# A change to a kernel

A Trainium2 kernel in Tile. Each change is traced through the code before it is run; then its result is given, and at the end why.

## The inputs

From the reference program:

~~~python
D_MODEL = 1024
BATCH = 1
SEQ = 2048
DEPTH = 1
PLE_DIM = 256
EXPAND = 2
D_MIX = EXPAND * D_MODEL
GLA_WIDTH = D_MIX // 2
GLA_HEADS = 4
GLA_KEY_WIDTH = GLA_WIDTH // 2
GLA_HEAD_K = GLA_KEY_WIDTH // GLA_HEADS
GLA_HEAD_V = GLA_WIDTH // GLA_HEADS
GLA_GATE_RANK = 16
GLA_GATE_NORMALIZER = 16.0
GLA_CHUNK = 64
SSD_WIDTH = D_MIX - GLA_WIDTH
SSD_HEAD_DIM = 64
SSD_HEADS = SSD_WIDTH // SSD_HEAD_DIM
SSD_GROUPS = 2
SSD_HEADS_PER_GROUP = SSD_HEADS // SSD_GROUPS
SSD_STATE = 128
SSD_CONV = 4
SSD_CHUNK = 64
SSD_CONV_DIM = SSD_WIDTH + 2 * SSD_GROUPS * SSD_STATE
EPS = 1e-6
SPLIT_SIZES = (GLA_KEY_WIDTH, GLA_KEY_WIDTH, GLA_WIDTH, GLA_WIDTH, GLA_GATE_RANK, SSD_WIDTH, SSD_CONV_DIM, SSD_HEADS)
D_IN_PROJ = sum(SPLIT_SIZES)
kernel_name = 'hymba_gla_ssd_hybrid_block'
_first_inputs = setup_inputs
_narrow_inputs = setup_inputs
~~~

The reference program's inputs, by name, type and shape:

~~~text
x: float32 [1, 2048, 1024]
p: float32 [1, 1, 2048, 256]
norm_w: float32 [1, 1024]
w_in: float32 [1, 1024, 5664]
gla_gate_up: float32 [1, 16, 512]
gla_gate_b: float32 [1, 512]
gla_norm_w: float32 [1, 256]
conv_w: float32 [1, 4, 1536]
conv_b: float32 [1, 1536]
dt_bias: float32 [1, 16]
a_log: float32 [1, 16]
d_skip: float32 [1, 16]
ssd_norm_w: float32 [1, 1024]
w_out: float32 [1, 2048, 1024]
w_pe: float32 [1, 256, 1024]
w_pe_gate: float32 [1, 1024, 1024]
pe_norm_w: float32 [1, 1024]
final_norm_w: float32 [1024]
~~~

## The kernel

This version passes the check below. Parts that the changes do not touch are left out, as marked.

~~~python
from contextlib import ExitStack
import concourse.bass as bass
from concourse import mybir
from concourse._compat import with_exitstack
F32 = mybir.dt.float32
F32R = mybir.dt.float32r
BF16 = mybir.dt.bfloat16
I32 = mybir.dt.int32
AF = mybir.ActivationFunctionType
ALU = mybir.AluOpType
PSUM = bass.MemoryType.PSUM
DRAM = bass.MemoryType.DRAM
P = 128
D = 1024
KT = D // P
TB = 512
NT = TB // P
EPS = 1e-6
GH = 4
SCALE_K = P ** -0.5
C_NW, C_PW, C_FW, C_SW, C_GW, C_D, C_CW, C_CB, C_DTB, C_AL = 0, 8, 16, 24, 32, 34, 42, 90, 102, 118
C_N = 134
M_ID, M_TRI, M_ONE, M_N = 0, 128, 256, 384
SB = {"tmp": 4, "wraw": 2, "whi": 4, "wlo": 4, "rb": 1, "urb": 1, "v": 1, "amh": 1, "bc": 2, "sg": 1, "qm": 2, "km": 2, "kn": 1, "st": 2,
      "bt": 1, "ctl": 1, "xs": 1, "cb": 1, "bn": 1, "xd": 2, "xh": 1, "ec": 1, "em": 3, "sq": 1, "lrT": 1}
T_B, T_C, T_XS, T_Z, T_Q, T_K = 0, 2, 4, 12, 20, 24
@with_exitstack
def hybrid_kernel(ctx, tc, x_nat, x_t, p_t, w_t, w_n0, w_n, w_o, w_g, w_p, prm, gup, cst, out):
    nc = tc.nc
    mm = nc.tensor.matmul
    act = nc.scalar.activation
    tt = nc.vector.tensor_tensor
    stt = nc.vector.scalar_tensor_tensor
    NB = x_t.shape[0]
    const = ctx.enter_context(tc.tile_pool(name="const", bufs=1))
    state = ctx.enter_context(tc.tile_pool(name="state", bufs=1))
    big = ctx.enter_context(tc.tile_pool(name="big", bufs=1))
    wp = ctx.enter_context(tc.tile_pool(name="wp", bufs=2))
    sb = ctx.enter_context(tc.tile_pool(name="sb", bufs=2))
    sm = ctx.enter_context(tc.tile_pool(name="sm", bufs=2))
    psd = ctx.enter_context(tc.tile_pool(name="psd", bufs=4, space=PSUM))
    pss = ctx.enter_context(tc.tile_pool(name="pss", bufs=4, space=PSUM))
    dr = ctx.enter_context(tc.tile_pool(name="dr", bufs=2, space=DRAM))
    cf = const.tile([P, M_N], F32, name="cf")
    pr = const.tile([P, C_N], F32, name="pr")
    nc.sync.dma_start(out=pr, in_=prm)
    ht0 = big.tile([P, KT, TB], F32, name="ht", tag="ht")
    raw0 = wp.tile([P, 1152], F32, name="wraw", tag="wraw", bufs=SB["wraw"])
    nc.sync.dma_start(out=ht0[:, 0, :], in_=x_t[0, :, 0, :])
    nc.sync.dma_start(out=raw0[:, 0:576], in_=w_n0[0, :, 0:576])
    nc.sync.dma_start(out=ht0[:, 1, :], in_=x_t[0, :, 1, :])
    nc.sync.dma_start(out=ht0[:, 2, :], in_=x_t[0, :, 2, :])
    nc.sync.dma_start(out=raw0[:, 576:1152], in_=w_n0[0, :, 576:1152])
    nc.sync.dma_start(out=ht0[:, 3, :], in_=x_t[0, :, 3, :])
    ident = cf[:, M_ID:M_ID + P]
    tri = cf[:, M_TRI:M_TRI + P]
    ones = cf[:, M_ONE:M_ONE + P]
    rst = const.tile([P, TB], BF16, name="rst")
    maski = const.tile([P, P], I32, name="maski")
    eps1 = const.tile([P, 1], F32, name="eps1")
    nc.vector.memset(eps1, EPS)
    eps4 = const.tile([P, 1], F32, name="eps4")
    nc.vector.memset(eps4, 4.0 * EPS)
    aneg = const.tile([P, 16], F32, name="aneg")
    act(out=aneg[:, 0:1], in_=eps1, func=AF.Exp)
    hcw = const.tile([P, 60], F32, name="hcw")
    hgw = const.tile([P, 2], F32, name="hgw")
    gst = const.tile([P, 512], F32R, name="gst")
    def late_consts():
        nc.gpsimd.memset(rst, 1.0)
        nc.gpsimd.memset(rst.rearrange("p (a b) -> p a b", b=P)[:, :, 0:1], 0.0)
        nc.vector.tensor_copy(out=maski, in_=tri)
        nc.vector.tensor_scalar_mul(out=hcw, in0=pr[:, C_CW:C_CW + 60], scalar1=0.5)
        nc.vector.tensor_scalar_mul(out=hgw, in0=pr[:, C_GW:C_GW + 2], scalar1=0.5)
        graw = sb.tile([P, 512], F32, name="graw", tag="tmp", bufs=SB["tmp"])
        nc.sync.dma_start(out=graw, in_=gup)
        nc.scalar.copy(out=gst, in_=graw)
        for r in (32, 96):
            tt(out=gst[r:r + 32], in0=graw[r:r + 32], in1=gst[r:r + 32].bitcast(F32), op=ALU.subtract)
    def first_loads():
        for k in range(4, KT):
            nc.sync.dma_start(out=ht0[:, k, :], in_=x_t[0, :, k, :])
    halo = state.tile([P, 12, 3], F32, name="halo")
    gT = []
    for h in range(GH):
        t = state.tile([P, 256], F32, name=f"gT{h}")
        nc.gpsimd.memset(t, 0.0)
        gT.append(t)
    sS = []
    for g in range(2):
        t = state.tile([P, 512], F32, name=f"sS{g}")
        nc.gpsimd.memset(t, 0.0)
        sS.append(t)
    gD = []
    for h in range(GH):
        t = sm.tile([P, NT + 1], F32, name="gD", tag=f"gD{h}", bufs=2)
        nc.gpsimd.memset(t, 0.0)
        gD.append(t)
    LAST_TAGS = {KT - 4: ("qm", "km", "qm", "km"), KT - 3: ("em", "em", "em", "amh")}
    plan = []
    for b in range(NB):
        def natural(src):
            plan.extend((src[i], 1152 if src is w_n0 else 1024, None) for i in range(2))
        def tseq(lst, tags=None):
            plan.extend((s, 1024, tags) for s in lst)
        def oseq(q):
            plan.extend((w_o[q, i], 1024, None) for i in range(4))
        natural(w_n0)
        if b == 0:
            natural(w_n[0])
        tseq([w_t[T_B], w_t[T_C]] + [w_t[T_XS + i] for i in range(2)])
        if b:
            natural(w_n[0])
        tseq([w_t[T_XS + i] for i in range(2, 4)])
        tseq([w_t[T_Q], w_t[T_K], w_t[T_Q + 1], w_t[T_K + 1]])
        tseq([w_t[T_Z + i] for i in range(4)])
        natural(w_n[1])
        natural(w_n[2])
        tseq([w_t[T_B + 1], w_t[T_C + 1]])
        oseq(2)
        tseq([w_t[T_XS + 4 + i] for i in range(2)])
        natural(w_n[3])
        tseq([w_t[T_XS + 4 + i] for i in range(2, 4)])
        natural(w_n[4])
        tseq([w_t[T_Q + 2], w_t[T_K + 2]])
        oseq(0)
        natural(w_n[5])
        natural(w_n[6])
        tseq([w_t[T_Q + 3], w_t[T_K + 3]])
        tseq([w_t[T_Z + 4 + i] for i in range(4)])
        oseq(1)
        oseq(3)
        for i in range(8):
            if i % 4 == 0:
                tseq([w_p[i // 4]])
            tseq([w_g[i]], LAST_TAGS.get(i) if b == NB - 1 else None)
    ready = []
    cursor = [0]
    def prep_w(raw=None):
        if cursor[0] == len(plan):
            return
        src, n, tags = plan[cursor[0]]
        cursor[0] += 1
        if raw is None:
            raw = wp.tile([P, n], F32, name="wraw", tag="wraw", bufs=SB["wraw"])
            nc.sync.dma_start(out=raw, in_=src)
        res = []
        hn = n // 2
        for i in range(2):
            pool, th, tl = (sb, tags[2 * i], tags[2 * i + 1]) if tags else (wp, "whi", "wlo")
            hi = pool.tile([P, hn], F32R, name="whi", tag=th, bufs=SB[th])
            lo = pool.tile([P, hn], F32R, name="wlo", tag=tl, bufs=SB[tl])
            s = raw[:, i * hn:(i + 1) * hn]
            nc.scalar.copy(out=hi, in_=s)
            tt(out=lo, in0=s, in1=hi.bitcast(F32), op=ALU.subtract)
            res.append((hi, lo))
        ready.append(res)
    def take_w():
        while len(ready) < 2 and cursor[0] < len(plan):
            prep_w()
        return ready.pop(0)
    side = []
    def step():
        for g in list(side):
            try:
                next(g)
            except StopIteration:
                side.remove(g)
    def drain(g):
        while g in side:
            step()
    def dense_t(rhi, rlo, n=TB, wt=None):
        ps = psd.tile([P, TB], F32, name="psd")[:, 0:n]
        wt = wt or take_w()
        for i in range(2):
            hi, lo = wt[i]
            for kk in range(4):
                k = 4 * i + kk
                sl = slice(kk * P, (kk + 1) * P)
                mm(out=ps, lhsT=hi[:, sl], rhs=rhi(k), start=(k == 0), stop=False)
                mm(out=ps, lhsT=hi[:, sl], rhs=rlo(k), start=False, stop=False)
                mm(out=ps, lhsT=lo[:, sl], rhs=rhi(k), start=False, stop=(k == KT - 1))
        return ps
    def dense_n(n, ug):
        per = 2 if n == 256 else 1
        banks = [psd.tile([P, TB], F32, name="psd") for _ in range(NT // per)]
        outs = [banks[t // per][:, (t % per) * n:(t % per + 1) * n] for t in range(NT)]
        for i in range(2):
            wt = take_w()
            for t in range(NT):
                for kk in range(4):
                    k = 4 * i + kk
                    hi, lo = wt[kk // 2]
                    sl = slice((kk % 2) * n, (kk % 2 + 1) * n)
                    ts = slice(t * P, (t + 1) * P)
                    first = k == 0 and t % per == 0
                    last = k == KT - 1
                    mm(out=outs[t], lhsT=ug(0, k)[:, ts], rhs=hi[:, sl], start=first, stop=False,
                       skip_group_check=True)
                    mm(out=outs[t], lhsT=ug(0, k)[:, ts], rhs=lo[:, sl], start=False, stop=False,
                       skip_group_check=True)
                    mm(out=outs[t], lhsT=ug(1, k)[:, ts], rhs=hi[:, sl], start=False, stop=last,
                       skip_group_check=True)
            if i == 0:
                step()
        return banks, outs
    def rsqrt_tiny(s, n, scale, eps):
        ms = sm.tile([P, n], F32, name="ms", tag="ms")
        nc.vector.tensor_scalar(out=ms, in0=s, scalar1=scale, scalar2=eps, op0=ALU.mult, op1=ALU.add)
        y = sm.tile([P, n], F32, name="yy", tag="yy")
        sh = sm.tile([P, n], I32, name="sh", tag="sh")
        nc.vector.tensor_scalar(out=sh, in0=ms.bitcast(I32), scalar1=1, scalar2=None,
                                op0=ALU.logical_shift_right)
        nc.vector.tensor_scalar(out=y.bitcast(I32), in0=sh, scalar1=-1, scalar2=0x5F3759DF,
                                op0=ALU.mult, op1=ALU.add)
        q = sm.tile([P, n], F32, name="qq", tag="qq")
        c = 0.375 ** 0.5
        tt(out=q, in0=y, in1=y, op=ALU.mult)
# ... lines 219 to 221 left out
        tt(out=q, in0=y, in1=y, op=ALU.mult)
        stt(out=q, in0=q, scalar=-0.5, in1=ms, op0=ALU.mult, op1=ALU.mult)
        stt(out=y, in0=q, scalar=1.5, in1=y, op0=ALU.add, op1=ALU.mult)
        return y
    def rstd_ln(ps, scale, eps_ap, n=TB, tag="rb"):
        ms = sb.tile([P, n], F32, name="rms", tag="tmp", bufs=SB["tmp"])
        act(out=ms, in_=ps, func=AF.Identity, scale=scale, bias=eps_ap)
        y = sb.tile([P, n], F32, name="rbc", tag=tag, bufs=SB[tag])
        act(out=y, in_=ms, func=AF.Ln)
        act(out=y, in_=y, func=AF.Exp, scale=-0.5)
        q = sb.tile([P, n], F32, name="rq", tag="tmp", bufs=SB["tmp"])
        act(out=q, in_=y, func=AF.Square)
        stt(out=q, in0=q, scalar=-0.5, in1=ms, op0=ALU.mult, op1=ALU.mult)
        stt(out=y, in0=q, scalar=1.5, in1=y, op0=ALU.add, op1=ALU.mult)
        return y
    def sum_bc(*parts, n=TB):
        ps = pss.tile([P, TB], F32, name="pss")[:, 0:n]
        for i, a in enumerate(parts):
            mm(out=ps, lhsT=ones, rhs=a, start=(i == 0), stop=(i == len(parts) - 1))
        return ps
    def rstd_tok(parts, scale, eps, n=TB):
        nt = n // P
        ps = pss.tile([P, TB], F32, name="pss")
        for i, a in enumerate(parts):
            for t in range(nt):
                mm(out=ps[:, t:t + 1], lhsT=a[:, t * P:(t + 1) * P], rhs=ones[:, 0:1],
                   start=(i == 0 and t == 0), stop=(i == len(parts) - 1), skip_group_check=True)
        return rsqrt_tiny(ps[:, 0:nt], nt, scale, eps)
    def bcast_tok(rs, nt=NT):
        dg = sb.tile([P, nt, P], F32, name="dg", tag="tmp", bufs=SB["tmp"])
        for t in range(nt):
            nc.vector.tensor_scalar_mul(out=dg[:, t, :], in0=ident, scalar1=rs[:, t:t + 1])
        return sum_bc(dg.rearrange("p a b -> p (a b)"), n=nt * P)
    class SumSq:
        def __init__(self, eng=None, tag="sq"):
            self.acc = None
            self.tag = tag
            self.eng = eng or nc.gpsimd
        def add(self, src, cs=slice(0, TB), last=False):
            if self.acc is None:
                self.acc = sb.tile([P, TB], F32, name="sq0", tag=self.tag, bufs=SB[self.tag])
                act(out=self.acc, in_=src, func=AF.Square)
                return
            sq = sb.tile([P, cs.stop - cs.start], F32, name="sqt", tag="tmp", bufs=SB["tmp"])
            act(out=sq, in_=src, func=AF.Square)
            if last:
                return (self.acc[:, cs], sq)
            self.eng.tensor_tensor(out=self.acc[:, cs], in0=self.acc[:, cs], in1=sq, op=ALU.add)
    def u_scale_steps(b, res):
        hs = sm.tile([P, 2, NT], F32, name="uss", tag="uss")
        for t in range(NT):
            r = slice(b * TB + t * P, b * TB + (t + 1) * P)
            xn = [sb.tile([P, D // 2], F32, name="xn", tag="bc", bufs=SB["bc"]) for _ in range(2)]
            for i in range(2):
                nc.sync.dma_start(out=xn[i], in_=x_nat[r, i * (D // 2):(i + 1) * (D // 2)])
            yield
            for i in range(2):
                act(out=xn[i], in_=xn[i], func=AF.Square, accum_out=hs[:, i, t:t + 1])
        ss = sm.tile([P, NT], F32, name="us", tag="us")
        tt(out=ss, in0=hs[:, 0], in1=hs[:, 1], op=ALU.add)
# ... lines 282 to 284 left out
        rb = sb.tile([P, TB], F32, name="urb", tag="urb", bufs=SB["urb"])
        nc.scalar.copy(out=rb, in_=ps)
        res.append(rb)
    def u_steps(b, rb, res, src=None):
        u = big.tile([P, 2, KT, TB], F32R, name="u", tag="u")
        res.append(u)
        for k in range(KT):
            xp = sb.tile([P, TB], F32, name="xp", tag="tmp", bufs=SB["tmp"])
            if src is None:
                nc.sync.dma_start(out=xp, in_=x_t[b, :, k, :])
            stt(out=xp, in0=xp if src is None else src[:, k, :], scalar=pr[:, C_NW + k:C_NW + k + 1], in1=rb, op0=ALU.mult, op1=ALU.mult)
            nc.scalar.copy(out=u[:, 0, k, :], in_=xp)
            eng = nc.gpsimd if src is None or k % 2 else nc.vector
            eng.tensor_tensor(out=u[:, 1, k, :], in0=xp, in1=u[:, 0, k, :].bitcast(F32), op=ALU.subtract)
            yield
    corr = []
    def halo_corr():
        w = hcw[:, 0:48].rearrange("p (c j) -> p c j", j=4)
        c = sm.tile([P, 12, 3], F32, name="corr", tag="corr", bufs=1)
        q = sm.tile([P, 12, 2], F32, name="corq", tag="corq", bufs=1)
        mul = nc.gpsimd.tensor_tensor
        mul(out=c, in0=halo, in1=w[:, :, 0:1].broadcast_to([P, 12, 3]), op=ALU.mult)
        for j in (1, 2):
            n = 3 - j
            mul(out=q[:, :, 0:n], in0=halo[:, :, j:3], in1=w[:, :, j:j + 1].broadcast_to([P, 12, n]), op=ALU.mult)
            mul(out=c[:, :, 0:n], in0=c[:, :, 0:n], in1=q[:, :, 0:n], op=ALU.add)
        corr[:] = [c]
    def conv_silu(ps, cc, dst):
        acc = sb.tile([P, TB], F32, name="acc", tag="tmp", bufs=SB["tmp"])
# ... lines 314 to 322 left out
        th = sb.tile([P, TB], F32, name="th", tag="tmp", bufs=SB["tmp"])
        act(out=th, in_=acc, func=AF.Tanh)
        stt(out=dst, in0=th, scalar=1.0, in1=acc, op0=ALU.add, op1=ALU.mult)
    def lr_steps(lrn, lrT, dtr, cx):
        lps = pss.tile([P, TB], F32, name="pss")
        for t in range(NT):
            nc.tensor.transpose(out=lps[:, t * P:(t + 1) * P], in_=lrn[:, t].rearrange("p a b -> p (a b)"),
                                identity=ident)
        nc.scalar.copy(out=lrT, in_=lps)
        tt(out=lrT[64:128], in0=lps[64:128], in1=lrT[64:128].bitcast(F32), op=ALU.subtract)
        NS = NT * 16
        flat = lambda a: a.rearrange("p a b -> p (a b)")
        dtf = flat(dtr)
        wk = sb.tile([P, 5, NS], F32, name="wk", tag="tmp", bufs=SB["tmp"])
# ... lines 337 to 341 left out
        tt(out=s1, in0=e, in1=r, op=ALU.mult)
        tt(out=s2, in0=s1, in1=s1, op=ALU.mult)
# ... lines 344 to 347 left out
        dt = sm.tile([P, NT, 16], F32, name="dt", tag="dt", bufs=1)
        stt(out=flat(dt), in0=dtf, scalar=0.0, in1=po, op0=ALU.max, op1=ALU.add)
        dta = sm.tile([P, NT, 16], F32, name="dta", tag="dta", bufs=1)
        tt(out=dta, in0=dt, in1=aneg.unsqueeze(1).broadcast_to([P, NT, 16]), op=ALU.mult)
# ... lines 352 to 356 left out
        cps = pss.tile([P, TB], F32, name="pss")
        mm(out=cps[:, 0:NS], lhsT=tri, rhs=flat(dta), start=True, stop=True)
        mm(out=cps[:, NS:2 * NS], lhsT=ones, rhs=flat(dta), start=True, stop=True)
        tps = pss.tile([P, TB], F32, name="pss")
        for t in range(NT):
            mm(out=tps[0:16, t * P:(t + 1) * P], lhsT=dta[:, t, :], rhs=tri, start=True, stop=True)
        ct = sb.tile([P, TB], F32, name="ct", tag="tmp", bufs=SB["tmp"])
        nc.vector.tensor_copy(out=ct[0:16], in_=tps[0:16])
        ect = sb.tile([P, TB], F32, name="ect", tag="tmp", bufs=SB["tmp"])
        act(out=ect[0:16], in_=tps[0:16], func=AF.Exp)
        cd = dr.tile([NT, 16, P], F32, name="cd")
        nc.gpsimd.dma_start(out=cd.rearrange("t h i -> h t i"), in_=ct[0:16].rearrange("h (t i) -> h t i", i=P))
        ecd = dr.tile([NT, 16, P], F32, name="ecd")
        nc.gpsimd.dma_start(out=ecd.rearrange("t h i -> h t i"), in_=ect[0:16].rearrange("h (t i) -> h t i", i=P))
        cum = sm.tile([P, NT, 16], F32, name="cum", tag="cum", bufs=1)
        nc.vector.tensor_copy(out=flat(cum), in_=cps[:, 0:NS])
        elast = sm.tile([P, NT, 16], F32, name="elast", tag="elast", bufs=1)
        act(out=flat(elast), in_=cps[:, NS:2 * NS], func=AF.Exp)
        dte = sm.tile([P, NT, 16], F32, name="dte", tag="dte", bufs=1)
        tt(out=flat(dte), in0=cps[:, NS:2 * NS], in1=flat(cum), op=ALU.subtract)
        act(out=flat(dte), in_=flat(dte), func=AF.Exp)
        cx.update(dt=dt, cum=cum, elast=elast, dte=dte, cd=cd, ecd=ecd)
    def loga_steps(lrT, heads, bcs):
        for h in heads:
            gps = pss.tile([P, TB], F32, name="pss")
            mm(out=gps, lhsT=gst[:, h * P:(h + 1) * P], rhs=lrT, start=True, stop=True)
            e = sb.tile([P, TB], F32, name="ge", tag="tmp", bufs=SB["tmp"])
            act(out=e, in_=gps, func=AF.Abs)
            act(out=e, in_=e, func=AF.Exp, scale=-1.0)
            act(out=e, in_=e, func=AF.Ln, bias=1.0)
            stt(out=e, in0=gps, scalar=0.0, in1=e, op0=ALU.min, op1=ALU.subtract)
            bc = sb.tile([P, NT, P], F32, name="bc", tag="bc", bufs=SB["bc"])
            nc.vector.tensor_tensor_scan(out=bc.rearrange("p a b -> p (a b)"), data0=rst, data1=e,
                                         initial=0.0, op0=ALU.mult, op1=ALU.add)
            bcs[h] = bc
        yield
    def gla_decay(h, bc):
        b63 = sm.tile([P, NT], F32, name="b63", tag="b63")
        nc.vector.tensor_copy(out=b63, in_=bc[:, :, 63])
        gd = sm.tile([P, NT + 1], F32, name="gD", tag=f"gD{h}", bufs=2)
        nc.vector.tensor_copy(out=gd[:, 0:1], in_=gD[h][:, NT:NT + 1])
        tt(out=gd[:, 1:NT + 1], in0=bc[:, :, P - 1], in1=b63, op=ALU.subtract)
        gD[h] = gd
        fs = sm.tile([P, NT], F32, name="fs", tag="fs")
        tt(out=fs, in0=gd[:, 0:NT], in1=b63, op=ALU.add)
        act(out=fs, in_=fs, func=AF.Exp, scale=1.0 / 16)
        tt(out=bc, in0=bc, in1=b63.unsqueeze(2).broadcast_to([P, NT, P]), op=ALU.subtract)
        qm = sb.tile([P, NT, P], F32, name="qm", tag="qm", bufs=SB["qm"])
        km = sb.tile([P, NT, P], F32, name="km", tag="km", bufs=SB["km"])
        act(out=qm, in_=bc, func=AF.Exp, scale=1.0 / 16)
        act(out=km, in_=bc, func=AF.Exp, scale=-1.0 / 16)
        return fs, qm, km
    def split3(ps, a, v, t, stop):
        mm(out=ps, lhsT=a[:, 0, t, :], rhs=v[:, 0, t, :], start=True, stop=False)
        mm(out=ps, lhsT=a[:, 0, t, :], rhs=v[:, 1, t, :], start=False, stop=False)
        mm(out=ps, lhsT=a[:, 1, t, :], rhs=v[:, 0, t, :], start=False, stop=stop)
    def gla_steps(h, v, sg, fs, qm, km, mq):
        sps = pss.tile([P, TB], F32, name="pss")
        tps = pss.tile([P, TB], F32, name="pss")
        for t in range(NT):
            mm(out=sps[:, t * P:(t + 1) * P], lhsT=km[:, t, :], rhs=qm[:, t, :], start=True, stop=True)
        am = sb.tile([P, NT, P], F32, name="am", tag="tmp", bufs=SB["tmp"])
        nc.gpsimd.memset(am, 0.0)
        nc.vector.copy_predicated(out=am, mask=maski.unsqueeze(1).broadcast_to([P, NT, P]),
                                  data=sps.rearrange("p (a b) -> p a b", b=P))
        amh = sb.tile([P, 2, NT, P], F32R, name="amh", tag="amh", bufs=SB["amh"])
        nc.scalar.copy(out=amh[:, 0], in_=am)
        tt(out=amh[:, 1], in0=am, in1=amh[:, 0].bitcast(F32), op=ALU.subtract)
        for t in range(NT):
            nc.tensor.transpose(out=tps[:, t * P:(t + 1) * P], in_=km[:, t, :], identity=ident)
        kn = sb.tile([P, 2, NT, P], F32R, name="kn", tag="kn", bufs=SB["kn"])
        tp3 = tps.rearrange("p (a b) -> p a b", b=P)
        nc.scalar.copy(out=kn[:, 0], in_=tp3)
        tt(out=kn[:, 1], in0=tp3, in1=kn[:, 0].bitcast(F32), op=ALU.subtract)
        yield
        ss = sm.tile([P, NT], F32, name="gss", tag="gss")
        rs_in = []
        for i in range(2):
            ops = pss.tile([P, TB], F32, name="pss")
            ups = pss.tile([P, TB], F32, name="pss")
            rs_in.append(ops)
            for j in range(2):
# ... lines 439 to 441 left out
                st = sb.tile([P, 256], F32, name="st", tag="st", bufs=SB["st"])
# ... lines 443 to 454 left out
        for e2 in range(2):
            ps = pss.tile([P, TB], F32, name="pss")
# ... lines 457 to 466 left out
    def ssd_steps(g, bt, ctl, xs, cx):
        h8 = slice(8 * g, 8 * g + 8)
        S = sS[g]
        S3 = S.rearrange("p (h c) -> p h c", c=64)
        dt, cum, elast, dte, cd, ecd = (cx[n] for n in ("dt", "cum", "elast", "dte", "cd", "ecd"))
        bps = pss.tile([P, TB], F32, name="pss")
        for t in range(NT):
            nc.tensor.transpose(out=bps[:, t * P:(t + 1) * P], in_=bt[:, t, :], identity=ident)
        bn = sb.tile([P, 2, NT, P], F32R, name="bn", tag="bn", bufs=SB["bn"])
        bp3 = bps.rearrange("p (a b) -> p a b", b=P)
        nc.scalar.copy(out=bn[:, 0], in_=bp3)
        tt(out=bn[:, 1], in0=bp3, in1=bn[:, 0].bitcast(F32), op=ALU.subtract)
        cps = pss.tile([P, TB], F32, name="pss")
        for t in range(NT):
            mm(out=cps[:, t * P:(t + 1) * P], lhsT=bt[:, t, :], rhs=ctl[:, t, :], start=True, stop=True)
        cb = sb.tile([P, NT, P], F32, name="cb", tag="cb", bufs=SB["cb"])
        tt(out=cb, in0=cps.rearrange("p (a b) -> p a b", b=P),
           in1=tri.unsqueeze(1).broadcast_to([P, NT, P]), op=ALU.mult)
        def make_x(t):
            xps = pss.tile([P, TB], F32, name="pss")
            for m in range(4):
                nc.tensor.transpose(out=xps[:, m * P:(m + 1) * P], in_=xs[:, m, t * P:(t + 1) * P], identity=ident)
            xd = sb.tile([P, 8, 64], F32, name="xd", tag="xd", bufs=SB["xd"])
            tt(out=xd, in0=xps.rearrange("p (h c) -> p h c", c=64),
               in1=dt[:, t, h8].unsqueeze(2).broadcast_to([P, 8, 64]), op=ALU.mult)
            xe = sb.tile([P, 8, 64], F32, name="xe", tag="tmp", bufs=SB["tmp"])
            nc.gpsimd.tensor_tensor(out=xe, in0=xd, in1=dte[:, t, h8].unsqueeze(2).broadcast_to([P, 8, 64]),
                                    op=ALU.mult)
            xh = sb.tile([P, 2, 512], F32R, name="xh", tag="xh", bufs=SB["xh"])
# ... lines 496 to 499 left out
        def make_m(t):
            ems = []
            for q in range(2):
                em = sb.tile([P, 4, P], F32, name="em", tag="em", bufs=SB["em"])
# ... lines 504 to 512 left out
            ec = sb.tile([P, 4, P], F32, name="ec", tag="ec", bufs=SB["ec"])
# ... lines 514 to 521 left out
        for t in range(NT):
# ... lines 523 to 525 left out
            ips = pss.tile([P, TB], F32, name="pss")
# ... lines 527 to 529 left out
            yps = pss.tile([P, TB], F32, name="pss")
# ... lines 531 to 534 left out
            nps = pss.tile([P, TB], F32, name="pss")
# ... lines 536 to 550 left out
    def ssd_norm_steps(g, xs, sqs, mq):
        yield
        ps = sum_bc(sqs.acc)
        y = rstd_ln(ps, 1.0 / 512, eps4)
        for m in range(4):
            stt(out=xs[:, m, :], in0=xs[:, m, :], scalar=pr[:, C_SW + 4 * g + m:C_SW + 4 * g + m + 1],
                in1=y, op0=ALU.mult, op1=ALU.mult)
            nc.scalar.copy(out=mq[:, 0, m, :], in_=xs[:, m, :])
            nc.gpsimd.tensor_tensor(out=mq[:, 1, m, :], in0=xs[:, m, :], in1=mq[:, 0, m, :].bitcast(F32), op=ALU.subtract)
    def final_steps(b, ht, parts, cs, deng, pool=()):
        n = cs.stop - cs.start
        if b == NB - 1:
# ... lines 563 to 565 left out
            if pool:
                yf = sb.tile([P, n], F32, name="yf", tag="urb", bufs=SB["urb"])
# ... lines 568 to 571 left out
        for d in range(KT):
# ... lines 573 to 577 left out
            else:
                stt(out=hd, in0=hd, scalar=w, in1=yf if yp is None else yp, op0=ALU.mult, op1=ALU.mult)
            if d % 2:
                deng.dma_start(out=out[b, :, d - 1:d + 1, cs], in_=ht[:, d - 1:d + 1, cs])
                yield
    def new_mq():
        return big.tile([P, 2, 4, TB], F32R, name="mq", tag="mq", bufs=2)
# ... lines 585 to 587 left out
    um = [new_mq(), new_mq()]
    usq = [SumSq(), SumSq(nc.vector, "urb")]
    def first_split(k):
        w = pr[:, C_NW + k:C_NW + k + 1]
        hi, lo = um[k // 4][:, 0, k % 4, :], um[k // 4][:, 1, k % 4, :]
        act(out=hi, in_=ht0[:, k, :], func=AF.Copy, scale=w)
        stt(out=lo, in0=ht0[:, k, :], scalar=w, in1=hi.bitcast(F32), op0=ALU.mult, op1=ALU.subtract)
    first_split(0)
    prep_w(raw0)
# ... lines 597 to 600 left out
    for k in range(4, KT):
        first_split(k)
        usq[k % 2].add(ht0[:, k, :])
        if k == 5:
            prep_w()
            nc.sync.dma_start(out=cf, in_=cst)
    tt(out=usq[0].acc, in0=usq[0].acc, in1=usq[1].acc, op=ALU.add)
    with tc.high_priority():
        rn = rstd_tok((usq[0].acc,), 1.0 / D, EPS)
    def first_u_steps():
        with tc.high_priority():
            rb = bcast_tok(rn)
        act(out=aneg, in_=pr[:, C_AL:C_AL + 16], func=AF.Exp)
        nc.vector.tensor_scalar_mul(out=aneg, in0=aneg, scalar1=-1.0)
        yield from u_steps(0, rb, ures, ht0)
    pending_final = None
    for b in range(NB):
        if b:
            u = ures.pop(0)
        else:
            gu = first_u_steps()
            side.append(gu)
            step()
        ug = lambda s, k: u[:, s, k, :]
        urhi = lambda k: u[:, 0, k, :]
        urlo = lambda k: u[:, 1, k, :]
        if pending_final is not None:
            side.append(pending_final)
        cx = {}
        bcs = {}
        umg = lambda s, k: um[k // 4][:, s, k % 4, :]
        vx = []
        def dense_v(h):
            n = 256 if h else 288
            if b == 0 and h == 0:
                banks, outs = dense_n(n, umg)
            else:
                banks, outs = dense_n(n, ug)
            v = sb.tile([P, 2, NT, 256], F32R, name="v", tag="v", bufs=SB["v"])
            if h == 0:
                for t in range(NT):
                    if b:
                        nc.scalar.copy(out=v[:, 0, t, :], in_=outs[t][:, 0:256])
                    else:
                        if t % 2 == 0:
                            vx.append(sb.tile([P, 2, 256], F32, name="vx", tag="em", bufs=SB["em"]))
                        act(out=vx[-1][:, t % 2, :], in_=outs[t][:, 0:256], func=AF.Copy, scale=rn[:, t:t + 1])
            else:
                for i in range(2):
                    ps = banks[i].rearrange("p (a b) -> p a b", b=256)
                    hi = v[:, 0, 2 * i:2 * i + 2, :]
                    nc.scalar.copy(out=hi, in_=ps)
                    tt(out=v[:, 1, 2 * i:2 * i + 2, :], in0=ps, in1=hi.bitcast(F32), op=ALU.subtract)
            return v, outs
        def g_unit(un=None, after=None):
            banks, outs = dense_n(256, un or ug)
            if after is not None:
                after()
            sg = sb.tile([P, NT, 256], F32, name="sg", tag="sg", bufs=SB["sg"])
            for i in range(2):
                sl = sg[:, 2 * i:2 * i + 2, :].rearrange("p a b -> p (a b)")
                src = banks[i]
                if un is not None:
                    src = sb.tile([P, TB], F32, name="gx", tag="tmp", bufs=SB["tmp"])
                    for j in range(2):
                        act(out=src[:, j * 256:(j + 1) * 256], in_=outs[2 * i + j], func=AF.Copy,
                            scale=rn[:, 2 * i + j:2 * i + j + 1])
                act(out=sl, in_=src, func=AF.Tanh, scale=0.5)
                stt(out=sl, in0=sl, scalar=1.0, in1=src, op0=ALU.add, op1=ALU.mult)
            return sg
        def qk_units(h):
            fs, qm, km = gla_decay(h, bcs[h])
            qf = qm.rearrange("p a b -> p (a b)")
            kf = km.rearrange("p a b -> p (a b)")
            ps = dense_t(urhi, urlo)
            stt(out=qf, in0=ps, scalar=SCALE_K, in1=qf, op0=ALU.mult, op1=ALU.mult)
            step()
            ps = dense_t(urhi, urlo)
            tt(out=kf, in0=ps, in1=kf, op=ALU.mult)
            step()
            return fs, qm, km
        def gla_units(h, v, mq, sg=None, fqk=None):
            if sg is None:
                sg = g_unit()
                step()
            gen = gla_steps(h, v, sg, *(fqk or qk_units(h)), mq)
            side.append(gen)
            return gen
        def ssd_units(g, before, between):
            ps = dense_t(urhi, urlo)
            bt = sb.tile([P, NT, P], F32, name="bt", tag="bt", bufs=SB["bt"])
# ... lines 692 to 694 left out
            ctl = sb.tile([P, NT, P], F32, name="ctl", tag="ctl", bufs=SB["ctl"])
# ... lines 696 to 698 left out
            xs = sb.tile([P, 4, TB], F32, name="xs", tag="xs", bufs=SB["xs"])
# ... lines 700 to 705 left out
            gen = ssd_steps(g, bt, ctl, xs, cx)
            side.append(gen)
            return xs, gen, mid
        def z_units(g, xs, mq):
            sqs = SumSq()
            for m in range(4):
                ps = dense_t(urhi, urlo)
                th = sb.tile([P, TB], F32, name="zth", tag="tmp", bufs=SB["tmp"])
                act(out=th, in_=ps, func=AF.Tanh, scale=0.5)
                stt(out=th, in0=th, scalar=1.0, in1=ps, op0=ALU.add, op1=ALU.mult)
                tt(out=xs[:, m, :], in0=xs[:, m, :], in1=th, op=ALU.mult)
                sqs.add(xs[:, m, :])
                step()
            gen = ssd_norm_steps(g, xs, sqs, mq)
            side.append(gen)
            return gen
        def out_proj(ht, mq, done=None):
            for d2 in range(4):
                wt = take_w()
                for i in range(2):
                    d = 2 * d2 + i
                    ps = psd.tile([P, TB], F32, name="psd")
                    hi, lo = wt[i]
                    for k in range(4):
                        sl = slice(k * P, (k + 1) * P)
                        mm(out=ps, lhsT=hi[:, sl], rhs=mq[:, 0, k, :], start=(k == 0), stop=False)
                        mm(out=ps, lhsT=hi[:, sl], rhs=mq[:, 1, k, :], start=False, stop=False)
                        mm(out=ps, lhsT=lo[:, sl], rhs=mq[:, 0, k, :], start=False, stop=(k == 3))
                    tt(out=ht[:, d, :], in0=ht[:, d, :], in1=ps, op=ALU.add)
                    if done is not None:
                        done(d)
                step()
        lrn = sb.tile([P, NT, 4, 32], F32, name="lrn", tag="xd", bufs=SB["xd"])
# ... lines 739 to 741 left out
        dtr = sm.tile([P, NT, 16], F32, name="dtr", tag="dtr", bufs=1)
        for t in range(NT):
            r = 1.0 if b else rn[:, t:t + 1]
            nc.vector.tensor_scalar_mul(out=lrn[:, t, :, 0:16],
                                        in0=outs[t][:, 256:272].unsqueeze(1).broadcast_to([P, 4, 16]), scalar1=r)
            stt(out=dtr[:, t, :], in0=outs[t][:, 272:288], scalar=r, in1=pr[:, C_DTB:C_DTB + 16],
                op0=ALU.mult, op1=ALU.add)
            if b:
                tt(out=v0[:, 1, t, :], in0=outs[t][:, 0:256], in1=v0[:, 0, t, :].bitcast(F32), op=ALU.subtract)
        step()
        if b == 0:
            late_consts()
            def first_evac():
                drain(gu)
                for i in range(2):
                    vs = v0[:, :, 2 * i:2 * i + 2, :]
                    nc.scalar.copy(out=vs[:, 0], in_=vx[i])
                    nc.gpsimd.tensor_tensor(out=vs[:, 1], in0=vx[i], in1=vs[:, 0].bitcast(F32), op=ALU.subtract)
            sg0 = g_unit(umg, first_evac)
            u = ures.pop(0)
        lrT = sb.tile([P, TB], F32R, name="lrT", tag="lrT", bufs=SB["lrT"])
        ps = dense_t(urhi, urlo)
        bt0 = sb.tile([P, NT, P], F32, name="bt", tag="bt", bufs=SB["bt"])
        conv_silu(ps, 8, bt0.rearrange("p a b -> p (a b)"))
        side.append(lr_steps(lrn, lrT, dtr, cx))
        step()
        ps = dense_t(urhi, urlo)
        ctl0 = sb.tile([P, NT, P], F32, name="ctl", tag="ctl", bufs=SB["ctl"])
        conv_silu(ps, 10, ctl0.rearrange("p a b -> p (a b)"))
        step()
        xs = sb.tile([P, 4, TB], F32, name="xs", tag="xs", bufs=SB["xs"])
        for m in range(4):
            ps = dense_t(urhi, urlo)
            conv_silu(ps, m, xs[:, m, :])
            if m == 1:
                side.append(loga_steps(lrT, (0, 1), bcs))
            step()
            if m == 1 and b:
                sg0 = g_unit()
                step()
        gs = ssd_steps(0, bt0, ctl0, xs, cx)
        side.append(gs)
        if b:
            ht = big.tile([P, KT, TB], F32, name="ht", tag="ht")
            nc.sync.dma_start(out=ht, in_=x_t[b])
        else:
            ht = ht0
        mqa = new_mq()
# ... lines 790 to 794 left out
        v1, _ = dense_v(1)
        step()
        g1 = gla_units(1, v1, mqa, None, fqk)
        def mid_v2():
            drain(g1)
            r = dense_v(2)[0]
            step()
            return r
        def mid_c():
            drain(gn)
            out_proj(ht, mqc)
            side.append(loga_steps(lrT, (2, 3), bcs))
        xs, gs, v2 = ssd_units(1, mid_c, mid_v2)
        mqb = new_mq()
# ... lines 809 to 811 left out
        v3, _ = dense_v(3)
        step()
        g3 = gla_units(3, v3, mqb)
        drain(gs)
        if b + 1 < NB:
            gr = u_scale_steps(b + 1, rbs)
            side.append(gr)
        mqd = new_mq()
        gn = z_units(1, xs, mqd)
        drain(g3)
        if b + 1 < NB:
            drain(gr)
        out_proj(ht, mqb)
        drain(gn)
        if b + 1 < NB:
            gu = u_steps(b + 1, rbs.pop(), ures)
            side.append(gu)
        hw = [None, None]
        hsq = SumSq()
        def h_done(d):
            if d % 4 == 0:
                hw[d // 4] = new_mq()
            hd = ht[:, d, :]
            w = pr[:, C_PW + d:C_PW + d + 1]
            hq = hw[d // 4]
            act(out=hq[:, 0, d % 4, :], in_=hd, func=AF.Copy, scale=w)
            stt(out=hq[:, 1, d % 4, :], in0=hd, scalar=w, in1=hq[:, 0, d % 4, :].bitcast(F32),
                op0=ALU.mult, op1=ALU.subtract)
            hsq.add(hd)
        out_proj(ht, mqd, h_done)
        praw = wp.tile([P, 2 * TB], F32, name="praw", tag="wraw", bufs=SB["wraw"])
        nc.sync.dma_start(out=praw, in_=p_t[b])
        pbl = sb.tile([P, 2, 2 * TB], F32R, name="pbl", tag="v", bufs=SB["v"])
        pb, pl = pbl[:, 0], pbl[:, 1]
        nc.scalar.copy(out=pb, in_=praw)
        tt(out=pl, in0=praw, in1=pb.bitcast(F32), op=ALU.subtract)
        yh = None
        last = b == NB - 1
        full, h0, h1 = slice(0, TB), slice(0, TB // 2), slice(TB // 2, TB)
        if last:
            jobs = [(d, full) for d in range(KT - 4)] + [(d, hf) for hf in (h0, h1) for d in range(KT - 4, KT)]
        else:
            jobs = [(d, full) for d in range(KT)]
        fsq = SumSq()
        gw = {}
        tails = []
        for d, cs in jobs:
            n = cs.stop - cs.start
            if d % 4 == 0 and cs.start == 0:
                wpe = take_w()
                pp = sb.tile([P, 4, TB], F32, name="pp", tag="xs", bufs=SB["xs"])
                for j in range(4):
                    pps = psd.tile([P, TB], F32, name="psd")
                    for k in range(2):
                        sl = slice(j * P, (j + 1) * P)
                        hi, lo = wpe[k]
                        ks = slice(k * TB, (k + 1) * TB)
                        mm(out=pps, lhsT=hi[:, sl], rhs=pb[:, ks], start=(k == 0), stop=False)
                        mm(out=pps, lhsT=hi[:, sl], rhs=pl[:, ks], start=False, stop=False)
                        mm(out=pps, lhsT=lo[:, sl], rhs=pb[:, ks], start=False, stop=(k == 1))
                    nc.scalar.copy(out=pp[:, j, :], in_=pps)
                if yh is None:
                    yh = rstd_ln(sum_bc(hsq.acc), 1.0 / D, eps1)
                step()
# ... lines 876 to 878 left out
            th = sb.tile([P, n], F32, name="gth", tag="tmp", bufs=SB["tmp"])
            tt(out=th, in0=yh[:, cs], in1=gps, op=ALU.mult)
            act(out=th, in_=th, func=AF.Tanh, scale=0.5)
            stt(out=th, in0=th, scalar=1.0, in1=pp[:, d % 4, cs], op0=ALU.add, op1=ALU.mult)
            stt(out=ht[:, d, cs], in0=th, scalar=0.5, in1=ht[:, d, cs], op0=ALU.mult, op1=ALU.add)
            parts = fsq.add(ht[:, d, cs], cs, last=(d == KT - 1 and last))
            step()
            if d == KT - 1:
                fin = final_steps(b, ht, parts or (fsq.acc,), cs, nc.sync if last else nc.gpsimd,
                                  (() if not last else range(4, 8) if cs.start == 0 else ()))
                if last:
                    tails.append(fin)
            if last and (d, cs) in jobs[-4:-1]:
                next(tails[0])
        while side:
            step()
        for f in tails:
# ... lines 896 to 898 left out
def pack(x, p, norm_w, w_in, gla_gate_up, gla_gate_b, gla_norm_w, conv_w, conv_b, dt_bias, a_log, d_skip,
# ... lines 900 to 905 left out
    T = x.shape[0]
    nb = T // TB
    f = np.float32
    def tchunk(m):
        r, n = m.shape
        return m.reshape(r // P, P, n // P, P).transpose(2, 1, 0, 3)
    def nchunk(m):
        n = m.shape[1]
        return m.reshape(2, 4, P, n).transpose(0, 2, 1, 3).reshape(2, P, 4 * n)
    o = {}
    q0, k0, v0, g0, l0, z0, x0, b0, c0, d0 = 0, 512, 1024, 2048, 3072, 3088, 4112, 5136, 5392, 5648
# ... lines 917 to 919 left out
    o["p_t"] = c(p.T.reshape(2, P, nb, TB).transpose(2, 1, 0, 3).reshape(nb, P, 2 * TB))
    o["w_t"] = c(np.concatenate([tchunk(w[:, a:a + n]) for a, n in tcols], 0).reshape(28, P, KT * P))
    o["w_n0"] = c(nchunk(np.concatenate([w[:, v0:v0 + 256], w[:, l0:l0 + 16], w[:, d0:d0 + 16]], 1)))
    nat = []
    for h in range(GH):
        if h:
            nat.append(nchunk(w[:, v0 + 256 * h:v0 + 256 * h + 256]))
        nat.append(nchunk(w[:, g0 + 256 * h:g0 + 256 * h + 256]))
    o["w_n"] = c(np.stack(nat))
    wo = np.asarray(w_out)[0].reshape(4, 4, P, 4, 2, P)
    o["w_o"] = c(wo.transpose(0, 3, 2, 4, 1, 5).reshape(4, 4, P, 1024))
    o["w_g"] = c(tchunk(np.asarray(w_pe_gate)[0]).reshape(8, P, KT * P))
    o["w_p"] = c(np.asarray(w_pe)[0].reshape(2, P, 2, 512).transpose(2, 1, 0, 3).reshape(2, P, 1024))
    def cols(a, n):
        return np.asarray(a).reshape(n, P).T
    rows = lambda a: np.broadcast_to(np.asarray(a).reshape(1, 16), (P, 16))
    cw = np.asarray(conv_w)[0].reshape(4, 12, P).transpose(2, 1, 0).reshape(P, 48)
# ... lines 937 to 946 left out
    o["cst"] = c(np.concatenate([np.eye(P, dtype=f), np.triu(np.ones((P, P), f)), np.ones((P, P), f)], 1))
    return o
_ORDER = ["x_nat", "x_t", "p_t", "w_t", "w_n0", "w_n", "w_o", "w_g", "w_p", "prm", "gup", "cst"]
def kernel(**inputs):
# ... lines 951 to 957 left out
    for name in _ORDER:
        a = packed[name]
        arrays[name] = a
        args.append(nc.dram_tensor(name, a.shape, mybir.dt.from_np(a.dtype), kind="ExternalInput").ap())
    nb = packed["x_t"].shape[0]
    args.append(nc.dram_tensor("out_t", (nb, P, KT, TB), F32, kind="ExternalOutput").ap())
# ... lines 964 to 966 left out
    y = np.asarray(r.results[0]["out_t"])
    return np.ascontiguousarray(y.transpose(0, 3, 2, 1).reshape(1, nb * TB, D))
~~~

## The check

Each version is built for the chip and then run in the instruction-level simulator with its race detector on. The run must end, and the outputs must be finite and agree with the reference within bounds. A version can fail by a data race, a semaphore race, a deadlock, NaN or inf, wrong values, a read of memory that it has not written, or a refusal by the build. The simulator fills memory that was never written with NaN and refuses most reads of bytes that still belong to an earlier tile. Tile gives a tile its slot at its first write; tiles of one tag take their slots in the order in which the code first writes them, while other ready work may be reordered; a deadlock over slots is found when the kernel is built.

## Change 1, to the kernel above

~~~diff
--- before.py
+++ after.py
@@ -21,7 +21,7 @@
 C_NW, C_PW, C_FW, C_SW, C_GW, C_D, C_CW, C_CB, C_DTB, C_AL = 0, 8, 16, 24, 32, 34, 42, 90, 102, 118
 C_N = 134
 M_ID, M_TRI, M_ONE, M_N = 0, 128, 256, 384
-SB = {"tmp": 4, "wraw": 2, "whi": 4, "wlo": 4, "rb": 1, "urb": 1, "v": 1, "amh": 1, "bc": 2, "sg": 1, "qm": 2, "km": 2, "kn": 1, "st": 2,
+SB = {"tmp": 4, "wraw": 2, "whl": 4, "rb": 1, "urb": 1, "v": 1, "amh": 1, "bc": 2, "sg": 1, "qm": 2, "km": 2, "kn": 1, "st": 2,
       "bt": 1, "ctl": 1, "xs": 1, "cb": 1, "bn": 1, "xd": 2, "xh": 1, "ec": 1, "em": 3, "sq": 1, "lrT": 1}
 T_B, T_C, T_XS, T_Z, T_Q, T_K = 0, 2, 4, 12, 20, 24
 @with_exitstack
@@ -100,63 +100,96 @@
     plan = []
     for b in range(NB):
         def natural(src):
-            plan.extend((src[i], 1152 if src is w_n0 else 1024, None) for i in range(2))
-        def tseq(lst, tags=None):
-            plan.extend((s, 1024, tags) for s in lst)
+            if src == 0:
+                plan.extend((w_n0[i], ("n0", i), 1152, b, None) for i in range(2))
+            else:
+                plan.extend((w_n[src - 1, i], ("n", src, i), 1024, b, None) for i in range(2))
+        def tseq(*lst):
+            plan.extend((w_t[j], ("t", j), 1024, b, None) for j in lst)
         def oseq(q):
-            plan.extend((w_o[q, i], 1024, None) for i in range(4))
-        natural(w_n0)
+            plan.extend((w_o[q, i], ("o", q, i), 1024, b, None) for i in range(4))
+        natural(0)
         if b == 0:
-            natural(w_n[0])
-        tseq([w_t[T_B], w_t[T_C]] + [w_t[T_XS + i] for i in range(2)])
+            natural(1)
+        tseq(T_B, T_C, T_XS, T_XS + 1)
         if b:
-            natural(w_n[0])
-        tseq([w_t[T_XS + i] for i in range(2, 4)])
-        tseq([w_t[T_Q], w_t[T_K], w_t[T_Q + 1], w_t[T_K + 1]])
-        tseq([w_t[T_Z + i] for i in range(4)])
-        natural(w_n[1])
-        natural(w_n[2])
-        tseq([w_t[T_B + 1], w_t[T_C + 1]])
+            natural(1)
+        tseq(T_XS + 2, T_XS + 3)
+        tseq(T_Q, T_K, T_Q + 1, T_K + 1)
+        tseq(*(T_Z + i for i in range(4)))
+        natural(2)
+        natural(3)
+        tseq(T_B + 1, T_C + 1)
         oseq(2)
-        tseq([w_t[T_XS + 4 + i] for i in range(2)])
-        natural(w_n[3])
-        tseq([w_t[T_XS + 4 + i] for i in range(2, 4)])
-        natural(w_n[4])
-        tseq([w_t[T_Q + 2], w_t[T_K + 2]])
+        tseq(T_XS + 4, T_XS + 5)
+        natural(4)
+        tseq(T_XS + 6, T_XS + 7)
+        natural(5)
+        tseq(T_Q + 2, T_K + 2)
         oseq(0)
-        natural(w_n[5])
-        natural(w_n[6])
-        tseq([w_t[T_Q + 3], w_t[T_K + 3]])
-        tseq([w_t[T_Z + 4 + i] for i in range(4)])
+        natural(6)
+        natural(7)
+        tseq(T_Q + 3, T_K + 3)
+        tseq(*(T_Z + 4 + i for i in range(4)))
         oseq(1)
         oseq(3)
         for i in range(8):
             if i % 4 == 0:
-                tseq([w_p[i // 4]])
-            tseq([w_g[i]], LAST_TAGS.get(i) if b == NB - 1 else None)
+                plan.append((w_p[i // 4], ("p", i // 4), 1024, b, None))
+            plan.append((w_g[i], ("g", i), 1024, b, LAST_TAGS.get(i) if b == NB - 1 else None))
     ready = []
     cursor = [0]
+    kept = {}
+    unsaved = []
+    def save_w():
+        while unsaved:
+            dst, t = unsaved.pop(0)
+            nc.sync.dma_start(out=dst, in_=t.bitcast(F32))
+    def split_w(src, key, n, raw):
+        if raw is None:
+            raw = wp.tile([P, n], F32, name="wraw", tag="wraw", bufs=SB["wraw"])
+            nc.sync.dma_start(out=raw, in_=src)
+        save_w()
+        hn = n // 2
+        kept[key] = dr.tile([2, P, 2, hn], F32, name="wk_" + "_".join(map(str, key)),
+                            tag="wk_" + "_".join(map(str, key)), bufs=1)
+        res = []
+        for i in range(2):
+            t = wp.tile([P, 2, hn], F32R, name="whl", tag="whl", bufs=SB["whl"])
+            s = raw[:, i * hn:(i + 1) * hn]
+            nc.scalar.copy(out=t[:, 0, :], in_=s)
+            tt(out=t[:, 1, :], in0=s, in1=t[:, 0, :].bitcast(F32), op=ALU.subtract)
+            unsaved.append((kept[key][i], t))
+            res.append((t[:, 0, :], t[:, 1, :]))
+        return res
+    def load_w(key, n, tags, at):
+        save_w()
+        hn = n // 2
+        res = []
+        for i in range(2):
+            if tags:
+                pair = []
+                for j in range(2):
+                    tg = tags[2 * i + j]
+                    t = sb.tile([P, hn], F32R, name="wsp", tag=tg, bufs=SB[tg])
+                    nc.sync.dma_start(out=t.bitcast(F32), in_=kept[key][i, :, j, :])
+                    pair.append(t)
+                res.append(tuple(pair))
+                continue
+            tg = "wraw" if at % 3 == 2 else "whl"
+            t = wp.tile([P, 2, hn], F32R, name="wkl", tag=tg, bufs=SB[tg])
+            nc.sync.dma_start(out=t.bitcast(F32), in_=kept[key][i])
+            res.append((t[:, 0, :], t[:, 1, :]))
+        return res
     def prep_w(raw=None):
         if cursor[0] == len(plan):
             return
-        src, n, tags = plan[cursor[0]]
+        src, key, n, pb_, tags = plan[cursor[0]]
+        at = cursor[0]
         cursor[0] += 1
-        if raw is None:
-            raw = wp.tile([P, n], F32, name="wraw", tag="wraw", bufs=SB["wraw"])
-            nc.sync.dma_start(out=raw, in_=src)
-        res = []
-        hn = n // 2
-        for i in range(2):
-            pool, th, tl = (sb, tags[2 * i], tags[2 * i + 1]) if tags else (wp, "whi", "wlo")
-            hi = pool.tile([P, hn], F32R, name="whi", tag=th, bufs=SB[th])
-            lo = pool.tile([P, hn], F32R, name="wlo", tag=tl, bufs=SB[tl])
-            s = raw[:, i * hn:(i + 1) * hn]
-            nc.scalar.copy(out=hi, in_=s)
-            tt(out=lo, in0=s, in1=hi.bitcast(F32), op=ALU.subtract)
-            res.append((hi, lo))
-        ready.append(res)
+        ready.append(split_w(src, key, n, raw) if pb_ == 0 else load_w(key, n, tags, at))
     def take_w():
-        while len(ready) < 2 and cursor[0] < len(plan):
+        while cursor[0] < len(plan) and len(ready) < (2 if plan[cursor[0]][3] == 0 else 3):
             prep_w()
         return ready.pop(0)
     side = []
@@ -839,7 +872,7 @@
                 op0=ALU.mult, op1=ALU.subtract)
             hsq.add(hd)
         out_proj(ht, mqd, h_done)
-        praw = wp.tile([P, 2 * TB], F32, name="praw", tag="wraw", bufs=SB["wraw"])
+        praw = sb.tile([P, 2 * TB], F32, name="praw", tag="sg", bufs=SB["sg"])
         nc.sync.dma_start(out=praw, in_=p_t[b])
         pbl = sb.tile([P, 2, 2 * TB], F32R, name="pbl", tag="v", bufs=SB["v"])
         pb, pl = pbl[:, 0], pbl[:, 1]
~~~

### Trace

1. The diff in order.
 - The `SB` line drops tags `whi` and `wlo` (4 slots each) and adds `whl` with 4 slots.
 - The plan entries become `(src, key, n, b, tags)`. `natural`, `tseq` and `oseq` now take indices.
 - New `kept`, `unsaved` and `save_w`: sync DMAs from weight tiles to DRAM tiles.
 - `split_w` holds the old split, now into one `[P, 2, hn]` tile, plus a `dr` tile `[2, P, 2, hn]` per key.
 - `load_w` covers blocks 1 and up: sync DMAs from `kept` into `whl`, `wraw` or the `LAST_TAGS` slots.
 - `prep_w` dispatches. `take_w` keeps 2 entries ready in block 0 and 3 afterwards.
 - `praw` moves from `wraw` to tag `sg` in pool `sb`.

2. Space. Before, `whi` and `wlo` held 4 × 576 × 4 = 9216 B each, 18432 B together. After, `whl` holds 4 × 2 × 576 × 4 = 18432 B. `wraw` stays at 1152 × 4 = 4608 B per slot. The largest `wkl` there is `[P, 2, 576]`, also 4608 B. `praw` is 4096 B and `sg` is `[P, 4, 256]` F32, also 4096 B. A tagged `wsp` is 2048 B, no larger than the tiles of `qm`, `km`, `em` and `amh`. SBUF does not grow. DRAM grows by about 70 tiles near 1 MiB each; the Trainium skill gives 24 GiB per pair of cores.

3. Plan order. `natural(1)` is the old `w_n[0]`, and `natural(2)` to `natural(7)` are `w_n[1]` to `w_n[6]` through `src - 1`. `tseq(T_XS + 6, T_XS + 7)` matches the old `T_XS + 4 + i` for i = 2, 3. The `w_o`, `w_p` and `w_g` order is unchanged. `take_w` reads field 3, which is `b`, and tests the cursor against `len(plan)` first. The generators are consumed inside `extend`, so `b` is bound correctly. One block has 60 entries before the last group and 10 in it: 70.

4. Are the keys unique, and is each written before its read? `w_t` indices cover 0 to 27 once per block; `("n0", i)` and `("n", src, i)` form different tag names. Block 0 runs `split_w` on all 70 keys and blocks 1 to 3 look up the same 70. The placement of `natural(1)` differs after block 0, but the key follows the source.

5. Is every kept tile saved before its SBUF slot is reused? Entry k is put on `unsaved` in its split; `save_w()` runs in the preparation of k + 1, ahead of that entry's tile writes. Entry k's slots go next to k + 2, those of 69 to 72. Entry 69 is saved by the `save_w()` at the head of `load_w` for 70, so nothing remains unsaved. The save is traced as a reader of `t`, so the slot is not released before it ends. The loads of block 1 read `kept[key][i]`, a Tile-tracked DRAM tile, so they wait on the save's completion. The skill's DMA page says queue order would not suffice; the tracked dependency supplies the semaphore.

6. Block 0 rotation. Taking k prepares k + 1 and pops k. Each entry takes two `whl` slots, so k and k + 1 fill four. Preparing k + 2 happens when k + 1 is taken, after the matmuls on k are in the code. No conflict until the boundary.

7. Boundary, taking entry 68: `ready` is [68], 69 is prepared, the cursor is 70 with `b` = 1, and the limit becomes 3. So `load_w` for 70 runs before 68 is popped. 70 % 3 = 1 gives `whl`, and both of its slots are those of 68, whose matmuls come later in the code. Does this deadlock? The load of 70 waits on the release of 68. That release needs the gate matmuls on 68 and the save of 68 (already traced when 69 was prepared). Neither depends on the load of 70, and the next `whl` tiles come after 70 in tag order. The scheduler holds the load until a slot is free and may schedule the ready matmuls and other sync DMAs first. The wait graph has no cycle. The load merely starts later.

8. The next trips. Taking 69: `ready` is [69, 70], 71 is prepared; 71 % 3 = 2 gives both `wraw` slots, last holding raw 68 and 69, read by their own splits. Taking 70 prepares 72 (`whl`), into the slots of 69, already used. Taking 71 prepares 73 (`whl`), into those of 70. Entry 74 takes `wraw` after 71. From here entry k and k + 3 share a tag class and slots, and k + 3 is prepared when k + 1 is taken. At 140 and 210 the index runs on without a reset, so the rotation does not slip.

9. Last block, offset 210. 275 is `w_p[1]`, 275 % 3 = 2, `wraw`. 276 and 277 carry tags; 278 goes to `wraw`, 279 to `whl`. Gates 4 to 7 serve two half-column passes, and lines 876 to 878, which take them, are left out. If all four stay live, they occupy `qm`/`km` twice each, `em` three times with `amh`, two `wraw`, two `whl`. All disjoint. 278 waits for 275, whose `pps` matmuls precede the taking of 276. 276 is now prepared when 274 is taken, one entry earlier than before. By then `drain(g3)` and `drain(gs)` have ended the generators for which the printed lines show those tags, so no later printed writer competes.

10. `praw` in `sg`, one slot. The previous owner is the `sg` of head 3, passed to the generator drained by `drain(g3)` before `out_proj(ht, mqb)`. `praw` is read only by the copy to `pb` and the subtraction to `pl`. The next `sg` tile is in the following block's `g_unit`. The order is linear. Moving it also keeps `wraw` free for step 8.

11. Operand legality. The save and load bitcast the F32R side to F32, and the DRAM side is F32, so sync issues no casting DMA, which the skill confines to GpSimd. Shapes are `[P, 2, hn]` to `kept[key][i]`, and `[P, hn]` from `kept[key][i, :, j, :]`; dim 0 is the partitions. First writing a tile through a bitcast also occurs at `y.bitcast(I32)`. The loaded bits are those that F32R writers produced in block 0, so the products are unchanged. Whether a builder check objects to an F32R matmul operand filled by an F32 DMA is something the Trainium skill does not say; a residual risk only.

12. Weighing. No printed line gives a race, a cycle or unwritten bytes. The riskiest access is the load of entry 70 into the slots of a not yet used entry 68, closed by the release that waits for all readers of 68, none of which needs 70. Second is the DRAM round trip, closed by tracked dependencies and the save ahead of each reuse. The forecast is that the version should pass, with the F32R producer question as the main doubt.

Verdict before the run: it passes the check (chance of passing: 75 in 100).

### Result

The version passed the check. It also gave the right result on a Trainium2 chip.

## Why change 1 passed

A near version deadlocked:

~~~text
DeadlockException: Deadlock detected!
Tile ht_9361 (needed by I-9362, InstDMACopy from kernel.py::819) is waiting for a slot of tag 'ht' (without tag= or offset=, a tile's tag is its name) of pool 'big' (bufs=1); all of that tag's slots are held by ht_5319.
Tile praw_8387 (needed by I-8388, InstDMACopy from kernel.py::876) is waiting for a slot of tag 'wraw' of pool 'wp' (bufs=2); all of that tag's slots are held by wkl_8340, wkl_8342.
Tile wkl_8445 (needed by I-8446, InstDMACopy from kernel.py::181) is waiting for a slot of tag 'whl' of pool 'wp' (bufs=4); all of that tag's slots are held by wkl_8292, wkl_8294, wkl_8392, wkl_8394.
[cut]
~~~

From that version to this one:

~~~diff
--- before.py
+++ after.py
@@ -873,5 +873,5 @@
             hsq.add(hd)
         out_proj(ht, mqd, h_done)
-        praw = wp.tile([P, 2 * TB], F32, name="praw", tag="wraw", bufs=SB["wraw"])
+        praw = sb.tile([P, 2 * TB], F32, name="praw", tag="sg", bufs=SB["sg"])
         nc.sync.dma_start(out=praw, in_=p_t[b])
         pbl = sb.tile([P, 2, 2 * TB], F32R, name="pbl", tag="v", bufs=SB["v"])
~~~

The likeliest break was a deadlock over `wraw`. `at % 3 == 2` now puts weights there, loaded ahead and held until their matmuls. In block 1, taking entry 129 leaves 130 (`w_p[0]`) and 131 (`w_g[0]`) in `ready`. Since 131 % 3 = 2, it fills both `wraw` slots before the code reaches `praw`.

In the near version `praw` asked for that same tag. The message says both slots are held by `wkl_8340, wkl_8342`, likely the two halves of 131. They are freed only after gate 0's matmuls. `praw` must first feed `pb` and the `pps` matmuls. Likely the gate's PSUM tile follows the `pps` tiles in tag `psd`; its lines are left out. The `whl` wait fits: 8292 and 8294 are likely 130, 8392 and 8394 are 132, and `wkl_8445` is 133. By the same count block 2 would meet it with entry 200 (not run).

`tag="sg", bufs=SB["sg"]` breaks this. No weight load uses `sg`, `LAST_TAGS` included, and head 3's `sg` goes to a generator ended by `drain(g3)`. The rule comes from the check and the message: first writes follow code order per tag, and a slot is freed only after its tile's readers. The original kernel was safe because `wraw` held only raw copies, consumed at once by their splits.

The trace in hindsight. In step 5, "ahead of that entry's tile writes" holds only for the `whl` tiles: in `split_w` the load into `raw` comes before `save_w()`, which is harmless because `raw` is in `wraw`. Step 10 decided it: it puts `praw` behind `drain(g3)` in `sg`. Its remark that the move "keeps `wraw` free for step 8" touches the real hazard, but the cycle with 131 is not traced, and step 12, which ranks the load of 70 first, does not list it. Steps 7 and 8 recount correctly: 70 reuses the `whl` slots of 68, 71 takes `wraw`, and k + 3 follows k. The result settles the doubts of steps 7 and 11: the boundary at 70 does not deadlock, and the build accepts these F32R operands filled by an F32 DMA from the `kept` DRAM tiles. Steps 9 and 10 rested partly on left-out gate and `gla_steps` lines.

To carry over. When prefetched tiles that live until a later matmul are placed in a tag, list every other tile of that tag and check that none is first written between a prefetch and its use, with all of that tag's slots held, while that use waits on it; run the index for each block, since 70 is not a multiple of 3.
